# A change to a kernel

A Trainium2 kernel in Tile. Each change is traced through the code before it is run; then its result is given, and at the end why.

## The inputs

From the reference program:

~~~python
D_MODEL = 1024
BATCH = 1
SEQ = 256
DEPTH = 2
N_MIXERS = 2
CONV_WIDTH = 3
N_HEADS = 8
HEAD_DIM = 64
V_DIM = 2 * HEAD_DIM
ROPE_THETA = 500000.0
ROT_DIM = HEAD_DIM // 4
Q_BLOCK = 128
D_FF = 2816
N_EXPERTS = 8
TOP_K = 2
D_FF_EXPERT = 3584
RMS_EPS = 1e-6
N_CONV_LAYERS = (DEPTH + 1) // 2
N_ATTN_LAYERS = DEPTH // 2
kernel_name = 'hybrid_shortconv_diffattn_moe_encoder'
_drawn_inputs = setup_inputs
def setup_inputs(seed: int = 0) -> dict:
    key = jax.random.key(seed)
    ks = iter(jax.random.split(key, 32))
    D = D_MODEL
    QKV = 2 * N_HEADS * HEAD_DIM * 2 + N_HEADS * V_DIM
    def nrm(shape, scale):
        return jax.random.normal(next(ks), shape, jnp.float32) * scale
    def gain(shape):
        return 1.0 + 0.05 * jax.random.normal(next(ks), shape, jnp.float32)
    return {
        'x': jax.random.normal(next(ks), (BATCH, SEQ, D), jnp.float32),
        'positions': jnp.broadcast_to(jnp.arange(SEQ, dtype=jnp.int32), (BATCH, SEQ)),
        'norm_mix': gain((DEPTH, D)),
        'norm_ffn': gain((DEPTH, D)),
        'conv_in': nrm((N_CONV_LAYERS, D, 3 * D), D ** -0.5),
        'conv_w': nrm((N_CONV_LAYERS, CONV_WIDTH, D), CONV_WIDTH ** -0.5),
        'conv_out': nrm((N_CONV_LAYERS, D, D), D ** -0.5),
        'attn_in': nrm((N_ATTN_LAYERS, D, QKV), D ** -0.5),
        'q_norm': gain((N_ATTN_LAYERS, HEAD_DIM)),
        'k_norm': gain((N_ATTN_LAYERS, HEAD_DIM)),
        'lam_q1': nrm((N_ATTN_LAYERS, HEAD_DIM), 0.1),
        'lam_k1': nrm((N_ATTN_LAYERS, HEAD_DIM), 0.1),
        'lam_q2': nrm((N_ATTN_LAYERS, HEAD_DIM), 0.1),
        'lam_k2': nrm((N_ATTN_LAYERS, HEAD_DIM), 0.1),
        'subln': gain((N_ATTN_LAYERS, V_DIM)),
        'attn_out': nrm((N_ATTN_LAYERS, N_HEADS * V_DIM, D), (N_HEADS * V_DIM) ** -0.5),
        'ffn_w1': nrm((N_CONV_LAYERS, D, D_FF), D ** -0.5),
        'ffn_w3': nrm((N_CONV_LAYERS, D, D_FF), D ** -0.5),
        'ffn_w2': nrm((N_CONV_LAYERS, D_FF, D), D_FF ** -0.5),
        'router': nrm((N_ATTN_LAYERS, D, N_EXPERTS), D ** -0.5),
        'moe_w1': nrm((N_ATTN_LAYERS, N_EXPERTS, D, D_FF_EXPERT), D ** -0.5),
        'moe_w3': nrm((N_ATTN_LAYERS, N_EXPERTS, D, D_FF_EXPERT), D ** -0.5),
        'moe_w2': nrm((N_ATTN_LAYERS, N_EXPERTS, D_FF_EXPERT, D), D_FF_EXPERT ** -0.5),
    }
def setup_inputs(seed=0):
    import zlib
    import numpy as np
    out = dict(_drawn_inputs(seed))
    spreads = {}
    factors = {'lam_q1': 3.224, 'lam_k1': 8.0, 'lam_q2': 2.744, 'lam_k2': 5.128}
    for name, (base, spread) in spreads.items():
        noise = np.random.default_rng([zlib.crc32(name.encode()), seed]).standard_normal(out[name].shape)
        drawn = base * np.exp(spread * noise) if base else spread * noise
        out[name] = jnp.asarray(drawn.astype(out[name].dtype))
    for name, factor in factors.items():
        out[name] = (out[name] * factor).astype(out[name].dtype)
    return out
~~~

## The kernel

This version passes the check below.

~~~python
import math
from contextlib import ExitStack
import numpy as np
import concourse.bass as bass
import concourse.tile as tile
from concourse import mybir
from concourse.bass import ds
from concourse._compat import with_exitstack
F32 = mybir.dt.float32
F32R = mybir.dt.float32r
I32 = mybir.dt.int32
BF16 = mybir.dt.bfloat16
AF = mybir.ActivationFunctionType
OP = mybir.AluOpType
AX = mybir.AxisListType
ET = mybir.EngineType
PSUM = bass.MemoryType.PSUM
P = 128
D = 1024
KD = D // P
NT = 256
NB = NT // P
DFF = 2816
KF = DFF // P
NE = 8
DFE = 3584
KE = DFE // P
NH = 8
HD = 64
ROT = 16
THETA = 500000.0
EPS = 1e-6
LAMBDA_INIT = 0.8 - 0.6 * math.exp(-0.3 * 1)
UNIT = 2048
HALF = UNIT // 2
RAW = 8
SPL = 3
GB = 4
HB = 1
def _round12(v):
    m, e = math.frexp(v)
    return math.ldexp(round(m * 4096.0), e - 12)
def _turn_parts(n):
    from fractions import Fraction
    pi = Fraction(3141592653589793238462643383279502884197169399375105820974944592307816406286,
                  10 ** 75)
    c = 1 / (2 * pi)
    out = []
    for _ in range(n):
        v = _round12(float(c))
        out.append(v)
        c -= Fraction(v)
    return out
@with_exitstack
def kernel_body(ctx: ExitStack, tc: tile.TileContext, x_in, positions, norm_mix, norm_ffn, conv_in,
                       conv_w, conv_out, attn_in, q_norm, k_norm, lam_q1, lam_k1, lam_q2, lam_k2, subln,
                       attn_out, ffn_w1, ffn_w3, ffn_w2, router, moe_w1, moe_w3, moe_w2, out):
    nc = tc.nc
    V, S, T = nc.vector, nc.scalar, nc.tensor
    const = ctx.enter_context(tc.tile_pool(name="const", bufs=1))
    small = ctx.enter_context(tc.tile_pool(name="small", bufs=2))
    rawp = ctx.enter_context(tc.tile_pool(name="raw", bufs=RAW))
    splp = ctx.enter_context(tc.tile_pool(name="spl", bufs=2 * SPL))
    work = ctx.enter_context(tc.tile_pool(name="work", bufs=2))
    psum = ctx.enter_context(tc.tile_pool(name="psum", bufs=4, space=PSUM))
    def mm_bank(name="mm"):
        return psum.tile([P, 512], F32, name=name, tag="mm", bufs=4)
    def yd_bank(name="yd"):
        return psum.tile([P, 512], F32, name=name, tag="yd", bufs=2)
    def tp_bank(name="tp"):
        return psum.tile([P, 512], F32, name=name, tag="tp", bufs=2)
    def tok(b):
        return slice(b * P, (b + 1) * P)
    def bcast(ap, off, n):
        return bass.AP(tensor=ap.tensor, offset=ap.offset + off, ap=[[0, P], [1, n]])
    def split(hi, lo, src):
        S.activation(hi, src, AF.Copy)
        V.tensor_tensor(lo, src, hi.bitcast(F32), op=OP.subtract)
    class Stream:
        def __init__(self, units):
            self.units = units
            self.raw = {}
            self.spl = {}
            self.nd = 0
            self.ns = 0
            self.done = 0
        def dma_to(self, j):
            while self.nd <= min(j, len(self.units) - 1):
                src, nk, nf = self.units[self.nd]
                r = rawp.tile([P, UNIT], F32, name="raw", tag="raw")
                nc.sync.dma_start(r[:, :nk * nf].rearrange("p (k f) -> p k f", k=nk), src)
                self.raw[self.nd] = r
                self.nd += 1
        def split_to(self, j):
            while self.ns <= min(j, len(self.units) - 1):
                i = self.ns
                self.dma_to(i)
                _, nk, nf = self.units[i]
                n = nk * nf // 2
                r = self.raw.pop(i)
                parts = []
                for h in range(2):
                    hi = splp.tile([P, HALF], F32R, name="whi", tag="whi")
                    lo = splp.tile([P, HALF], F32R, name="wlo", tag="wlo")
                    split(hi[:, :n], lo[:, :n], r[:, h * n:(h + 1) * n])
                    parts.append([t[:, :n].rearrange("p (k f) -> p k f", k=nk // 2) for t in (hi, lo)])
                self.spl[i] = parts
                self.ns += 1
                self.dma_to(i + RAW)
        def get(self, i):
            self.split_to(i)
            return self.spl[i]
        def release(self, ahead=SPL):
            self.spl.pop(self.done)
            self.done += 1
            self.split_to(self.done - 1 + ahead)
    def cols(w, c0, cw, k0, nk):
        return (w[k0 * P:(k0 + nk) * P, c0:c0 + cw].rearrange("(k p) f -> p k f", p=P), nk, cw)
    def down_units(w, k0, k1):
        return [cols(w, 0, D, k, 2) for k in range(k0, k1, 2)]
    ci, co = conv_in[0], conv_out[0]
    f1, f3, f2 = ffn_w1[0], ffn_w3[0], ffn_w2[0]
    ai, ao = attn_in[0], attn_out[0]
    units = []
    for j in range(4):
        for part in (1, 2, 0):
            units.append(cols(ci, part * D + j * 256, 256, 0, KD))
    units += down_units(co, 0, KD)
    FCH = [(c0, min(512, DFF - c0)) for c0 in range(0, DFF, 512)]
    FPARTS = [(0, 3), (3, len(FCH))]
    for n0, n1 in FPARTS:
        for c0, cw in FCH[n0:n1]:
            nk = min(KD, UNIT // cw)
            for w in (f1, f3):
                for k0 in range(0, KD, nk):
                    units.append(cols(w, c0, cw, k0, nk))
        units += down_units(f2, 4 * n0, min(4 * n1, KF))
    for c0 in (0, 1024, 2048, 512, 1536, 2560):
        for k0 in (0, 4):
            units.append(cols(ai, c0, 512, k0, 4))
    units += down_units(ao, 0, KD)
    ECH = DFE // 512
    def expert_units(w1, w3, w2):
        us = []
        for n in range(ECH):
            for w in (w1, w3):
                for k0 in (0, 4):
                    us.append(cols(w, n * 512, 512, k0, 4))
            if n >= 1:
                us += down_units(w2, 4 * n - 4, 4 * n)
        return us + down_units(w2, KE - 4, KE)
    for e in range(NE):
        units += expert_units(moe_w1[0, e], moe_w3[0, e], moe_w2[0, e])
    st = Stream(units)
    x = const.tile([P, NB, D], F32)
    xf = x_in.rearrange("o (b p) d -> (o b) p d", p=P)
    outf = out.rearrange("o (b p) d -> (o b) p d", p=P)
    gains = {}
    def load_gain(key, ap, row):
        g = work.tile([P, D], F32, name="gain", tag="gain", bufs=1)
        nc.gpsimd.dma_start(g, bcast(ap, row * D, D))
        gains[key] = g
    phases = ctx.enter_context(ExitStack())
    hp = phases.enter_context(tc.tile_pool(name="hp", bufs=1))
    ph1 = ctx.enter_context(ExitStack())
    p1 = ph1.enter_context(tc.tile_pool(name="p1", bufs=1))
    jp = p1.tile([P, P], I32)
    nc.gpsimd.iota(jp, pattern=[[1, P]], base=0, channel_multiplier=-1)
    ident = const.tile([P, P], F32)
    V.tensor_scalar(ident, jp, 0.0, None, op0=OP.is_equal)
    nc.sync.dma_start(x[:, 0, :], xf[0])
    nc.sync.dma_start(x[:, 1, :], xf[1])
    load_gain("conv", norm_mix, 0)
    st.dma_to(0)
    rows = p1.tile([24, P], F32)
    nc.sync.dma_start(rows, conv_w.rearrange("o l (k p) -> (o l k) p", p=P))
    posi = p1.tile([P, NB], I32)
    nc.sync.dma_start(posi, positions.rearrange("o (b p) -> p (o b)", p=P))
    rows2 = p1.tile([3 + KD, P], F32)
    for c in range(2):
        nc.sync.dma_start(rows2[0:1, c * HD:(c + 1) * HD], q_norm)
        nc.sync.dma_start(rows2[1:2, c * HD:(c + 1) * HD], k_norm)
    nc.sync.dma_start(rows2[2:3, :], subln)
    nc.sync.dma_start(rows2[3:3 + KD, :], norm_ffn[1:2].rearrange("l (k p) -> (l k) p", p=P))
    grot = p1.tile([P, 2, ROT], F32)
    lams = p1.tile([P, 4, HD], F32)
    nc.sync.dma_start(grot[:, 0, :], bcast(q_norm, 0, ROT))
    nc.sync.dma_start(grot[:, 1, :], bcast(k_norm, 0, ROT))
    for i, a in enumerate((lam_q1, lam_k1, lam_q2, lam_k2)):
        nc.sync.dma_start(lams[:, i, :], bcast(a, 0, HD))
    rsb = p1.tile([P, KD, NE], F32)
    nc.sync.dma_start(rsb, router[0].rearrange("(k p) e -> p k e", p=P))
    st.dma_to(RAW - 1)
    warm = const.tile([P, 1], F32)
    V.memset(warm, 0.0)
    S.activation(warm, warm, AF.Silu)
    slot1 = const.tile([P, P], F32)
    nc.gpsimd.iota(slot1, pattern=[[1, P]], base=1, channel_multiplier=0, allow_small_or_imprecise_dtypes=True)
    jme = p1.tile([P, NE, NE], F32)
    nc.gpsimd.iota(jme, pattern=[[-1, NE], [1, NE]], base=0, channel_multiplier=0,
                   allow_small_or_imprecise_dtypes=True)
    lower = const.tile([P, NE, NE], F32)
    tri = const.tile([P, P], BF16)
    ones = const.tile([P, P], BF16)
    def rsqrt(m, n):
        def t_(name, dt=F32):
            return small.tile([P, n], dt, name=name, tag=f"{name}{n}")
        yi = t_("ry", I32)
        V.tensor_scalar(yi, m.bitcast(I32), -0.5, float(0x5f3759df), op0=OP.mult, op1=OP.add)
        y = yi.bitcast(F32)
        def times(out, a, c, y):
            if n == 1:
                V.scalar_tensor_tensor(out, a, c, y, op0=OP.mult if c is m else OP.add, op1=OP.mult)
            elif c is m:
                V.tensor_tensor(out, a, m, op=OP.mult)
                V.tensor_tensor(out, out, y, op=OP.mult)
            else:
                V.scalar_tensor_tensor(out, a, c, y, op0=OP.add, op1=OP.mult)
        r, p, q, y1 = t_("rt"), t_("rp"), t_("rq"), t_("rz")
        times(r, y, m, y)
        V.tensor_scalar(p, r, 0.375, -1.25, op0=OP.mult, op1=OP.add)
        V.tensor_tensor(q, p, r, op=OP.mult)
        times(y1, q, 1.875, y)
        r, p, y2 = t_("rt"), t_("rp"), t_("rz")
        times(r, y1, m, y1)
        V.tensor_scalar(p, r, -0.5, 1.5, op0=OP.mult, op1=OP.add)
        V.tensor_tensor(y2, p, y1, op=OP.mult)
        return y2
    ys = {}
    def squares(b, i, y, ss):
        c = slice(i * 512, (i + 1) * 512)
        S.activation(y[:, c], x[:, b, c], AF.Square, scale=D ** -0.5, accum_out=ss[:, i:i + 1])
    def norm_begin():
        return work.tile([P, D], F32, name="y", tag="y"), small.tile([P, 2], F32, name="ss", tag="ss")
    def norm_end(b, key, y, ss):
        m = small.tile([P, 1], F32, name="ms", tag="ms")
        V.tensor_scalar(m, ss[:, 0:1], ss[:, 1:2], EPS, op0=OP.add, op1=OP.add)
        rstd = rsqrt(m, 1)
        for i in range(2):
            c = slice(i * 512, (i + 1) * 512)
            V.scalar_tensor_tensor(y[:, c], x[:, b, c], rstd, gains[key][:, c], op0=OP.mult, op1=OP.mult)
        ys[b] = y
        return rstd
    def norm_pre(b, key):
        y, ss = norm_begin()
        for i in range(2):
            squares(b, i, y, ss)
        return norm_end(b, key, y, ss)
    def transpose4(src, c0=0):
        tp = tp_bank()
        for c in range(4):
            T.transpose(tp[:, c * P:(c + 1) * P], src[:, (c0 + c) * P:(c0 + c + 1) * P], ident)
        return tp.rearrange("p (c t) -> p c t", c=4)
    def norm_T(b, hh, hl):
        for q in range(2):
            c = slice(4 * q, 4 * q + 4)
            split(hh[:, c, tok(b)], hl[:, c, tok(b)], transpose4(ys[b], 4 * q))
    def proj(outs, xt, w, tsl, first, last, c0=0, cw=None):
        cw = cw or w[0][0].shape[2] // len(outs)
        nk = w[0][0].shape[1]
        for h, (hi, lo) in enumerate(w):
            for kk in range(nk):
                xh, xl, c = xt(h * nk + kk)
                a, l = xh[:, c, tsl], xl[:, c, tsl]
                for i, o in enumerate(outs):
                    T.matmul(o, lhsT=a, rhs=hi[:, kk, c0 + i * cw:c0 + (i + 1) * cw], start=first and h + kk == 0, stop=False)
                for i, o in enumerate(outs):
                    T.matmul(o, lhsT=a, rhs=lo[:, kk, c0 + i * cw:c0 + (i + 1) * cw], start=False, stop=False)
                for i, o in enumerate(outs):
                    T.matmul(o, lhsT=l, rhs=hi[:, kk, c0 + i * cw:c0 + (i + 1) * cw], start=False,
                             stop=last and h == 1 and kk == nk - 1)
    def whole(xh, xl, k0=0):
        return lambda k: (xh, xl, k0 + k)
    def chunked(tiles, k0):
        return lambda k: (*tiles[(k0 + k) // 4], (k0 + k) % 4)
    def order(n, lead_in, lead_out):
        lead_out = min(lead_out, n - lead_in)
        seq = []
        for i0, i1, step in ((0, lead_in, lead_in), (lead_in, n - lead_out, 1), (n - lead_out, n, lead_out)):
            for i in range(i0, i1, max(step, 1)):
                for b in range(NB):
                    seq += [(b, j) for j in range(i, i + step)]
        return seq
    def add_x(b, banks, halves=(0, 1)):
        for i in halves:
            bank = banks[i]
            V.tensor_tensor(x[:, b, i * 512:(i + 1) * 512], bank, x[:, b, i * 512:(i + 1) * 512], op=OP.add)
    class Down:
        def __init__(self, u0, nu, xt):
            self.u0, self.nu, self.xt = u0, nu, xt
            self.banks = {}
        def step(self, b, i):
            if i == 0:
                f = yd_bank if b == 0 else mm_bank
                self.banks[b] = [f("yd0"), f("yd1")]
            proj(self.banks[b], self.xt(2 * i), st.get(self.u0 + i), tok(b), i == 0, i == self.nu - 1)
            if i == self.nu - 1:
                add_x(b, self.banks[b])
            if b == NB - 1:
                st.release()
        def last(self, b, n, then=lambda half: None):
            for half in range(2):
                for i in range(self.nu - n, self.nu):
                    proj([self.banks[b][half]], self.xt(2 * i), st.get(self.u0 + i), tok(b), i == 0,
                         i == self.nu - 1, half * 512, 512)
                    if half == 1 and b == NB - 1 and i < self.nu - 1:
                        st.release()
                add_x(b, self.banks[b], (half,))
                then(half)
            if b == NB - 1:
                st.release()
    def hpair():
        return (hp.tile([P, KD, NT], F32R, name="hh", tag="hh"), hp.tile([P, KD, NT], F32R, name="hl", tag="hl"))
    later = prepare_attention(dict(nc=nc, V=V, S=S, T=T, const=const, p1=p1, posi=posi, grot=grot, lams=lams, rows2=rows2,
                                   ident=ident, tp_bank=tp_bank, rsb=rsb, jme=jme, lower=lower, jp=jp, tri=tri,
                                   ones=ones), got := {})
    def spare(n):
        for _ in range(n):
            next(later, None)
    with ph1:
        hh, hl = hpair()
        for b in range(NB):
            norm_pre(b, "conv")
        for b in range(NB):
            norm_T(b, hh, hl)
        st.split_to(SPL - 1)
        load_gain("ffn", norm_ffn, 0)
        tpc = tp_bank()
        T.transpose(tpc[:, 0:24], rows, ident[:24, :24])
        cw_col = const.tile([P, 24], F32)
        V.tensor_copy(cw_col, tpc[:, 0:24])
        def gtile():
            return (p1.tile([P, 4, NT], F32R, name="gh", tag="gh", bufs=GB),
                    p1.tile([P, 4, NT], F32R, name="gl", tag="gl", bufs=GB))
        def cproj(u):
            parts = st.get(u)
            bank = mm_bank()
            for m in range(2):
                o = bank[:, m * NT:(m + 1) * NT]
                for k in range(KD):
                    hi, lo = parts[k // 4]
                    w = hi[:, k % 4, m * P:(m + 1) * P]
                    T.matmul(o, lhsT=w, rhs=hh[:, k, :], start=k == 0, stop=False)
                    T.matmul(o, lhsT=w, rhs=hl[:, k, :], start=False, stop=False)
                    T.matmul(o, lhsT=lo[:, k % 4, m * P:(m + 1) * P], rhs=hh[:, k, :], start=False,
                             stop=k == KD - 1)
            st.release()
            return bank
        zt = {}
        for j in range(4):
            pc = cproj(3 * j)
            csb = work.tile([P, 512], F32, name="csb", tag="w0")
            S.activation(csb, pc, AF.Copy)
            spare(2)
            pv = cproj(3 * j + 1)
            u = p1.tile([P, 2, NT + 2], F32, name="u", tag="u")
            V.memset(u[:, :, 0:1], 0.0)
            V.memset(u[:, :, NT + 1:NT + 2], 0.0)
            V.tensor_tensor(u[:, :, 1:NT + 1], pv.rearrange("p (m t) -> p m t", m=2),
                            csb.rearrange("p (m t) -> p m t", m=2), op=OP.mult)
            cv = work.tile([P, 2, NT], F32, name="cv", tag="w1")
            for m in range(2):
                wc = [cw_col[:, jj * 8 + 2 * j + m:jj * 8 + 2 * j + m + 1] for jj in range(3)]
                V.tensor_scalar(cv[:, m, :], u[:, m, 0:NT], wc[0], None, op0=OP.mult)
                for jj in (1, 2):
                    V.scalar_tensor_tensor(cv[:, m, :], u[:, m, jj:jj + NT], wc[jj], cv[:, m, :],
                                           op0=OP.mult, op1=OP.add)
            spare(2)
            pb = cproj(3 * j + 2)
            z = work.tile([P, 2, NT], F32, name="z", tag="w0")
            V.tensor_tensor(z, pb.rearrange("p (m t) -> p m t", m=2), cv, op=OP.mult)
            if j % 2 == 0:
                zt[j // 2] = gtile()
            c = slice(2 * (j % 2), 2 * (j % 2) + 2)
            split(zt[j // 2][0][:, c, :], zt[j // 2][1][:, c, :], z)
            spare(2)
        u0 = 12
        def finish(dn, seq, key, nxt, hh, hl):
            for n, (b, i) in enumerate(seq):
                if b < HB and i >= dn.nu - 3:
                    if i == dn.nu - 1:
                        dn.last(b, 3)
                else:
                    dn.step(b, i)
                if i == dn.nu - 1:
                    norm_pre(b, key)
                    if b == 0:
                        norm_T(0, hh, hl)
                    else:
                        load_gain(*nxt)
        hh, hl = hpair()
        finish(Down(u0, 4, lambda k0: chunked(zt, k0)), order(4, 1, 3), "ffn", ("attn", norm_mix, 1), hh, hl)
        u0 += 4
        for part, (n0, n1) in enumerate(FPARTS):
            seq = []
            for n in range(n0, n1):
                nk = min(KD, UNIT // FCH[n][1])
                seq += [(n, which, k0, nk) for which in (1, 3) for k0 in range(0, KD, nk)]
            hb, s1b, gt = {}, {}, {}
            def ffn_unit(b, i):
                n, which, k0, nk = seq[i]
                cw = FCH[n][1]
                if k0 == 0:
                    hb[b] = mm_bank(f"h{which}")
                o = hb[b][:, :cw]
                proj([o], whole(hh, hl, k0), st.get(u0 + i), tok(b), k0 == 0, k0 + nk == KD)
                if b == NB - 1:
                    st.release()
                if k0 + nk < KD:
                    return
                if which == 1:
                    s1b[b] = work.tile([P, 512], F32, name="s1", tag="w0")
                    S.activation(s1b[b][:, :cw], o, AF.Silu)
                    return
                g = work.tile([P, 512], F32, name="g", tag="w1")
                V.tensor_tensor(g[:, :cw], o, s1b[b][:, :cw], op=OP.mult)
                m = cw // P
                tp = tp_bank()
                for c in range(m):
                    T.transpose(tp[:, c * P:(c + 1) * P], g[:, c * P:(c + 1) * P], ident)
                if n not in gt:
                    gt[n] = gtile()
                split(gt[n][0][:, :m, tok(b)], gt[n][1][:, :m, tok(b)],
                      tp[:, :cw].rearrange("p (c t) -> p c t", c=m))
            for j, (b, i) in enumerate(order(len(seq), SPL if part == 0 else 0, 0)):
                if part == 0 and j == 2:
                    norm_T(1, hh, hl)
                ffn_unit(b, i)
                spare(1)
            u0 += len(seq)
            k0, k1 = 4 * n0, min(4 * n1, KF)
            nu = (k1 - k0) // 2
            dn = Down(u0, nu, lambda k, k0=k0, gt=gt: chunked(gt, k0 + k))
            if part == 0:
                for b, i in order(nu, 0, 0):
                    dn.step(b, i)
                    spare(2)
            else:
                hh, hl = hpair()
                finish(dn, order(nu, 0, SPL), "attn", ("moe", norm_ffn, 1), hh, hl)
            u0 += nu
        spare(1000)
    rope_q, rope_k, gcol2, neglam, gsub, rg = got["all"]
    with ExitStack() as ph:
        p2 = ph.enter_context(tc.tile_pool(name="p2", bufs=1))
        qT = p2.tile([P, NH, NT], F32, name="qT")
        kz = p2.tile([P, NH, 2, NT], F32, name="kz", tag="kz")
        nc.gpsimd.memset(kz[0:HD, :, 1, :], 0.0)
        nc.gpsimd.memset(kz[HD:P, :, 0, :], 0.0)
        vt = {}
        qkb, qkn, ssd = {}, {}, {}
        qkv = [("q", 0), ("k", 0), ("v", 0), ("q", 1), ("k", 1), ("v", 1)]
        def qk_unit(b, i):
            name, j = qkv[i // 2]
            if i % 2 == 0:
                qkb[b, name, j] = mm_bank("qkv")
            bank = qkb[b, name, j]
            proj([bank], whole(hh, hl, 4 * (i % 2)), st.get(u0 + i), tok(b), i % 2 == 0, i % 2 == 1)
            if b == NB - 1:
                st.release()
            if i % 2 == 0:
                return
            if name == "v":
                if j == 0:
                    vt[b] = work.tile([P, D], F32, name="vt", tag="y")
                S.activation(vt[b][:, j * 512:(j + 1) * 512], bank, AF.Copy)
                return
            if (name, b) == ("q", 0):
                ssd[j] = small.tile([P, 32], F32, name="ss32", tag="ss32")
            t = p2.tile([P, 8, HD], F32, name="qkn", tag="t2k", bufs=6)
            S.activation(t.rearrange("p a d -> p (a d)"), bank, AF.Copy)
            sq = work.tile([P, 8, HD], F32, name="sq", tag="w0")
            S.activation(sq.rearrange("p a d -> p (a d)"), bank, AF.Square, scale=HD ** -0.5)
            o = 16 * b + (0 if name == "q" else 8)
            V.tensor_reduce(ssd[j][:, o:o + 8], sq, axis=AX.X, op=OP.add)
            qkn[b, name, j] = t
        def qk_norm(j):
            m = small.tile([P, 32], F32, name="m32", tag="m32")
            V.tensor_scalar(m, ssd[j], EPS, None, op0=OP.add)
            rstd = rsqrt(m, 32)
            H = ROT // 2
            for b in range(NB):
                for nm, o, (c, s) in (("q", 16 * b, rope_q), ("k", 16 * b + 8, rope_k)):
                    t = qkn[b, nm, j]
                    V.tensor_tensor(t, t, rstd[:, o:o + 8].unsqueeze(2).to_broadcast([P, 8, HD]), op=OP.mult)
                    r = p2.tile([P, 8, ROT], F32, name="rot", tag="rot")
                    rs = p2.tile([P, 8, ROT], F32, name="rots", tag="rots")
                    V.tensor_tensor(r, t[:, :, 0:ROT], c[:, b, None, :].to_broadcast([P, 8, ROT]), op=OP.mult)
                    V.tensor_tensor(rs[:, :, 0:H], t[:, :, H:ROT], s[:, b, None, 0:H].to_broadcast([P, 8, H]),
                                    op=OP.mult)
                    V.tensor_tensor(rs[:, :, H:ROT], t[:, :, 0:H], s[:, b, None, H:ROT].to_broadcast([P, 8, H]),
                                    op=OP.mult)
                    V.tensor_tensor(t[:, :, 0:ROT], r, rs, op=OP.add)
        def qk_T(b, j):
            h = slice(4 * j, 4 * j + 4)
            tv = transpose4(qkn.pop((b, "q", j)).rearrange("p a d -> p (a d)"))
            S.activation(qT[:, h, tok(b)], tv, AF.Copy, scale=gcol2[:, 0:1])
            tv = transpose4(qkn.pop((b, "k", j)).rearrange("p a d -> p (a d)"))
            for c in range(2):
                r = slice(c * HD, (c + 1) * HD)
                S.activation(kz[r, h, c, tok(b)], tv[r], AF.Copy, scale=gcol2[r, 1:2])
        steps = [(b, h) for h0 in (0, 4) for b in range(NB) for h in range(h0, h0 + 4)]
        av, pr, an, osb, oss = {}, {}, {}, {}, {}
        def scores(i):
            b, h = steps[i]
            sc = mm_bank("sc")
            T.matmul(sc, lhsT=qT[:, h, tok(b)], rhs=kz[:, h].rearrange("p c k -> p (c k)"), start=True, stop=True)
            s3 = sc.rearrange("p (c k) -> p c k", c=2)
            nmx = small.tile([P, 2], F32, name="nmx", tag="nmx")
            V.tensor_reduce(nmx, s3, axis=AX.X, op=OP.max, negate=True)
            p = p2.tile([P, 2, NT], F32, name="p", tag="t2k", bufs=6)
            sm = small.tile([P, 2], F32, name="sm", tag="sm", bufs=4)
            for c in range(2):
                S.activation(p[:, c, :], s3[:, c, :], AF.Exp, bias=nmx[:, c:c + 1], accum_out=sm[:, c:c + 1])
            pr[i] = (p, sm)
        def weigh(i):
            p, sm = pr.pop(i)
            r = small.tile([P, 2], F32, name="r", tag="r", bufs=4)
            V.reciprocal(r, sm)
            w = small.tile([P, 1], F32, name="w", tag="w")
            V.scalar_tensor_tensor(w, r[:, 1:2], sm[:, 0:1], neglam, op0=OP.mult, op1=OP.mult)
            a = p2.tile([P, NT], F32, name="a", tag="a", bufs=2)
            V.scalar_tensor_tensor(a, p[:, 1, :], w, p[:, 0, :], op0=OP.mult, op1=OP.add)
            an[i] = (a, r)
        def weights_T(i):
            a, r = an.pop(i)
            tp = tp_bank()
            for kb in range(NB):
                T.transpose(tp[:, kb * P:(kb + 1) * P], a[:, kb * P:(kb + 1) * P], ident)
            aT = p2.tile([P, NT], F32, name="aT", tag="aT", bufs=2)
            S.activation(aT, tp[:, :NT], AF.Copy)
            av[i] = (aT, r, tp)
        def attend(i):
            b, h = steps[i]
            aT, r, tp = av.pop(i)
            o = tp[:, NT:2 * NT]
            for kb in range(NB):
                T.matmul(o[:, :P], lhsT=aT[:, kb * P:(kb + 1) * P], rhs=vt[kb][:, h * P:(h + 1) * P],
                         start=kb == 0, stop=kb == NB - 1)
            q, c = b, h // 4
            if h % 4 == 0:
                osb[b, c] = work.tile([P, 4, P], F32, name="osb", tag="w1")
                oss[b, c] = small.tile([P, 4], F32, name="os", tag="os")
            ob = osb[b, c]
            S.activation(ob[:, h % 4, :], o[:, :P], AF.Copy, scale=r[:, 0:1])
            S.activation(o[:, P:2 * P], ob[:, h % 4, :], AF.Square, accum_out=oss[b, c][:, h % 4:h % 4 + 1])
            if h % 4 == 3:
                m = small.tile([P, 4], F32, name="m4", tag="m4")
                V.tensor_scalar(m, oss[b, c], 1.0 / P, EPS, op0=OP.mult, op1=OP.add)
                rstd = rsqrt(m, 4)
                V.tensor_tensor(ob, ob, rstd.unsqueeze(2).to_broadcast([P, 4, P]), op=OP.mult)
        def o_T(b, q):
            tv = transpose4(osb.pop((b, q)).rearrange("p c e -> p (c e)"))
            o = oh[:, 4 * q:4 * q + 4, tok(b)]
            S.activation(o, tv, AF.Copy, scale=gsub)
            V.scalar_tensor_tensor(ol[:, 4 * q:4 * q + 4, tok(b)], tv, gsub, o.bitcast(F32), op0=OP.mult,
                                   op1=OP.subtract)
        def step(i):
            weights_T(i)
            if i + 1 < 16:
                weigh(i + 1)
            for n in (i + 2,):
                if n < 16:
                    scores(n)
            if i >= 1:
                attend(i - 1)
        for j, (b, i) in enumerate(order(6, SPL, 0)):
            if j == 2:
                norm_T(1, hh, hl)
            qk_unit(b, i)
            if (b, i) == (1, 3):
                qk_norm(0)
        qk_unit(0, 6)
        qk_unit(1, 6)
        qk_T(0, 0)
        qk_T(1, 0)
        scores(0)
        scores(1)
        weigh(0)
        for j, (b, i) in enumerate(order(5, 0, 0)):
            qk_unit(b, i + 7)
            if (b, i + 7) == (1, 9):
                qk_norm(1)
            if 1 <= j < 7:
                step(j - 1)
        u0 += 12
        oh, ol = hpair()
        o_T(0, 0)
        qk_T(0, 1)
        qk_T(1, 1)
        down = Down(u0, 4, lambda k0: whole(oh, ol, k0))
        for i in range(6, 16):
            step(i)
            if i == 9:
                o_T(1, 0)
            if i == 13:
                o_T(0, 1)
        attend(15)
        for i in range(3):
            down.step(0, i)
        down.step(1, 0)
        down.step(0, 3)
        o_T(1, 1)
        rstds = {}
        xt = p2.tile([P, NH, 2, NT], F32, name="xt", tag="kz").rearrange("p h c k -> p (h c k)")
        logit = const.tile([P, NB, NE], F32, name="logit")
        sel1 = const.tile([P, NB, NE], F32, name="sel1")
        sel = const.tile([P, NB, NE], BF16, name="sel")
        lgs, nrm = {}, {}
        def route_half(b, q):
            if q == 0:
                lgs[b] = yd_bank("lg")
                nrm[b] = norm_begin()
            lg = lgs[b]
            o = (b * KD + 4 * q) * P
            S.activation(xt[:, o:o + 512].rearrange("p (c t) -> p c t", c=4),
                         transpose4(x[:, b, :], 4 * q), AF.Copy)
            squares(b, q, *nrm[b])
            for k in range(4 * q, 4 * q + 4):
                o = (b * KD + k) * P
                T.matmul(lg[:, :NE], lhsT=xt[:, o:o + P], rhs=rg[:, k, :], start=k == 0, stop=k == KD - 1)
        def rank_block(b):
            V.tensor_copy(logit[:, b, :], lgs[b][:, :NE])
            lj = logit[:, b, None, :].to_broadcast([P, NE, NE])
            le = logit[:, b, :].unsqueeze(2).to_broadcast([P, NE, NE])
            gt = small.tile([P, NE, NE], F32, name="gt", tag="gt", bufs=2)
            eq = small.tile([P, NE, NE], F32, name="eq", tag="eq", bufs=2)
            V.tensor_tensor(eq, lj, le, op=OP.is_equal)
            V.tensor_tensor(gt, lj, le, op=OP.is_gt)
            V.tensor_tensor(eq, eq, lower, op=OP.mult)
            V.tensor_tensor(gt, gt, eq, op=OP.add)
            rank = small.tile([P, NE], F32, name="rank", tag="rank", bufs=2)
            V.tensor_reduce(rank, gt, axis=AX.X, op=OP.add)
            V.tensor_scalar(sel[:, b, :], rank, 1.5, None, op0=OP.is_lt)
            V.tensor_scalar(sel1[:, b, :], rank, 0.5, None, op0=OP.is_lt)
        for q in range(2):
            route_half(0, q)
        rank_block(0)
        rstds[0] = norm_end(0, "moe", *nrm[0])
        down.last(1, 3, lambda q: route_half(1, q))
        rank_block(1)
        rstds[1] = norm_end(1, "moe", *nrm[1])
        u0 += 4
    phases.close()
    p3 = ctx.enter_context(tc.tile_pool(name="p3", bufs=1))
    hm = ys
    def bc(t):
        return t.unsqueeze(2).to_broadcast([P, NB, NE])
    def small2(name):
        return p3.tile([P, NB], F32, name=name)
    def small8(name):
        return p3.tile([P, NB, NE], F32, name=name)
    pp = tp_bank("pos")
    T.matmul(pp[:, 0:NE], lhsT=tri, rhs=sel[:, 0, :], start=True, stop=True)
    T.matmul(pp[:, NE:2 * NE], lhsT=ones, rhs=sel[:, 0, :], start=True, stop=False)
    T.matmul(pp[:, NE:2 * NE], lhsT=tri, rhs=sel[:, 1, :], start=False, stop=True)
    posm = small8("posm")
    V.scalar_tensor_tensor(posm, pp[:, :2 * NE].rearrange("p (b e) -> p b e", b=NB), 1.0, sel, op0=OP.add,
                           op1=OP.mult)
    def one_hot(e, slots):
        pe = p3.tile([P, NB, P], F32, name="pe", tag="pe", bufs=2)
        for b in range(NB):
            V.tensor_scalar(pe[:, b, :], slots, posm[:, b, e:e + 1], None, op0=OP.is_equal)
        return pe
    def gather(pe):
        xh = p3.tile([P, KD, P], F32R, name="xh", tag="xh", bufs=2)
        xl = p3.tile([P, KD, P], F32R, name="xl", tag="xl", bufs=2)
        for q in range(2):
            tp = tp_bank()
            for c in range(4):
                k = 4 * q + c
                for b in range(NB):
                    T.matmul(tp[:, c * P:(c + 1) * P], lhsT=hm[b][:, k * P:(k + 1) * P], rhs=pe[:, b, :],
                             start=b == 0, stop=b == NB - 1)
            split(xh[:, 4 * q:4 * q + 4, :], xl[:, 4 * q:4 * q + 4, :], tp.rearrange("p (c t) -> p c t", c=4))
        return xh, xl
    comb = small8("comb")
    def gates():
        m1, m2 = small2("m1"), small2("m2")
        V.tensor_reduce(m1, logit, axis=AX.X, op=OP.max)
        rest = small8("rest")
        V.scalar_tensor_tensor(rest, sel1, -3.0e38, logit, op0=OP.mult, op1=OP.add)
        V.tensor_reduce(m2, rest, axis=AX.X, op=OP.max)
        dm = small2("dm")
        V.tensor_tensor(dm, m2, m1, op=OP.subtract)
        e2 = small2("e2")
        for b in range(NB):
            S.activation(e2[:, b:b + 1], dm[:, b:b + 1], AF.Exp, scale=rstds[b])
        g1 = small2("g1")
        V.tensor_scalar(g1, e2, 1.0, None, op0=OP.add)
        V.reciprocal(g1, g1)
        g2 = small2("g2")
        V.tensor_tensor(g2, e2, g1, op=OP.mult)
        sel2 = small8("sel2")
        V.tensor_tensor(sel2, sel, sel1, op=OP.subtract)
        V.tensor_tensor(comb, sel1, bc(g1), op=OP.mult)
        V.tensor_tensor(sel2, sel2, bc(g2), op=OP.mult)
        V.tensor_tensor(comb, comb, sel2, op=OP.add)
    cmaxi = p3.tile([P, 1], I32, name="cmaxi")
    def count_max():
        cn = tp_bank("cnt")
        for b in range(NB):
            T.matmul(cn[:, :NE], lhsT=ones, rhs=sel[:, b, :], start=b == 0, stop=b == NB - 1)
        cmax = p3.tile([P, 1], F32, name="cmax")
        V.tensor_reduce(cmax, cn[:, :NE], axis=AX.X, op=OP.max)
        V.tensor_copy(cmaxi, cmax)
    def route_back(pe, e):
        tp = tp_bank()
        for b in range(NB):
            T.transpose(tp[:, b * P:(b + 1) * P], pe[:, b, :], ident)
        for b in range(NB):
            T.matmul(tp[:, NB * P:NB * P + 1], lhsT=pe[:, b, :], rhs=comb[:, b, e:e + 1], start=b == 0,
                     stop=b == NB - 1)
        pT = p3.tile([P, NT], F32R, name="pT", tag="pT", bufs=2)
        S.activation(pT, tp[:, :NT], AF.Copy)
        gate = p3.tile([P, 1], F32, name="gate", tag="gate", bufs=2)
        V.tensor_copy(gate, tp[:, NT:NT + 1])
        return pT, gate
    def expert(s, u0, xh, xl, hooks=()):
        hooks = dict(hooks)
        full = slice(0, P)
        gt = {}
        u = u0
        yb = []
        def after():
            s.release()
            if u - u0 in hooks:
                hooks[u - u0]()
        def down(n):
            nonlocal u
            if n == 0:
                yb.extend([yd_bank("y0"), yd_bank("y1")])
            for i in range(2):
                proj(yb, chunked(gt, 4 * n + 2 * i), s.get(u), full, n + i == 0, (n, i) == (ECH - 1, 1))
                u += 1
                after()
        for n in range(ECH):
            h1, h3 = mm_bank("h1"), mm_bank("h3")
            for which, bank in ((1, h1), (3, h3)):
                for half in range(2):
                    proj([bank], whole(xh, xl, 4 * half), s.get(u), full, half == 0, half == 1)
                    u += 1
                    if which == 1 and half == 1:
                        s1 = work.tile([P, 512], F32, name="s1", tag="w0")
                        S.activation(s1, h1, AF.Silu)
                    if which == 3 and half == 1:
                        g = work.tile([P, 512], F32, name="g", tag="w1")
                        V.tensor_tensor(g, h3, s1, op=OP.mult)
                        gt[n] = (p3.tile([P, 4, P], F32R, name="gh3", tag="gh", bufs=3),
                                 p3.tile([P, 4, P], F32R, name="gl3", tag="gl", bufs=3))
                        split(*gt[n], transpose4(g))
                    after()
            if n >= 1:
                down(n - 1)
        down(ECH - 1)
        return u, yb
    def scale_y(yb, gate):
        yh = p3.tile([P, D], F32R, name="yh", tag="yh")
        yl = p3.tile([P, D], F32R, name="yl", tag="yl")
        for i in range(2):
            c = slice(i * 512, (i + 1) * 512)
            S.activation(yh[:, c], yb[i], AF.Copy, scale=gate)
            V.scalar_tensor_tensor(yl[:, c], yb[i], gate, yh[:, c].bitcast(F32), op0=OP.mult, op1=OP.subtract)
        return yh, yl
    def scatter(pT, yh, yl, b, bank_of=yd_bank, store=False):
        for i in range(2):
            c = slice(i * 512, (i + 1) * 512)
            bank = bank_of("sct")
            T.matmul(bank, lhsT=pT[:, tok(b)], rhs=yh[:, c], start=True, stop=False)
            T.matmul(bank, lhsT=pT[:, tok(b)], rhs=yl[:, c], start=False, stop=True)
            V.tensor_tensor(x[:, b, c], bank, x[:, b, c], op=OP.add)
            if store:
                nc.sync.dma_start(outf[b][:, c], x[:, b, c])
    pe = one_hot(0, slot1)
    xh, xl = gather(pe)
    last = None
    for e in range(NE):
        box = {}
        def back(b, last=last):
            if last is not None:
                scatter(*last, b)
        def early(e=e):
            if e == 0:
                gates()
                count_max()
        def hot(e=e, pe=pe):
            box["back"] = route_back(pe, e)
            if e + 1 < NE:
                box["pe"] = one_hot(e + 1, slot1)
        def ahead(e=e):
            if e + 1 < NE:
                box["x"] = gather(box["pe"])
        u0, yb = expert(st, u0, xh, xl, {1: early, 2: lambda: back(0), 4: lambda: back(1), 30: hot, 33: ahead})
        pT, gate = box["back"]
        yh, yl = scale_y(yb, gate)
        last = (pT, yh, yl)
        if e + 1 < NE:
            pe, (xh, xl) = box["pe"], box["x"]
    for b in range(NB):
        scatter(*last, b, mm_bank, store=True)
    flag = nc.values_load(cmaxi[0:1, 0:1], min_val=0, max_val=NT)
    with tc.If(flag > P):
        slots = p3.tile([P, P], F32, name="slots2")
        V.tensor_scalar(slots, slot1, float(P), None, op0=OP.add)
        with tc.For_i(0, NE, 1) as ei:
            w1e = moe_w1[0, ds(ei, 1)].rearrange("o k f -> (o k) f")
            w3e = moe_w3[0, ds(ei, 1)].rearrange("o k f -> (o k) f")
            w2e = moe_w2[0, ds(ei, 1)].rearrange("o k f -> (o k) f")
            s2 = Stream(expert_units(w1e, w3e, w2e))
            pe2 = one_hot(0, slots)
            xh2, xl2 = gather(pe2)
            pT2, gate2 = route_back(pe2, 0)
            _, yb2 = expert(s2, 0, xh2, xl2)
            yh2, yl2 = scale_y(yb2, gate2)
            for b in range(NB):
                scatter(pT2, yh2, yl2, b)
            for t in (posm, comb):
                sh = p3.tile([P, NB, NE], F32, name="sh", tag="sh")
                V.tensor_copy(sh, t)
                V.tensor_copy(t[:, :, 0:NE - 1], sh[:, :, 1:NE])
        for b in range(NB):
            nc.sync.dma_start(outf[b], x[:, b, :])
def prepare_attention(g, got):
    nc, V, S, T = g["nc"], g["V"], g["S"], g["T"]
    rsb, jme, lower, jp, tri, ones = (g[n] for n in ("rsb", "jme", "lower", "jp", "tri", "ones"))
    p1, const, posi, grot, lams, rows2 = g["p1"], g["const"], g["posi"], g["grot"], g["lams"], g["rows2"]
    H = ROT // 2
    freq = p1.tile([P, H], F32, name="freq")
    for i in range(H):
        V.memset(freq[:, i:i + 1], float(np.float32(THETA ** (-2 * i / ROT))))
    yield
    posf = p1.tile([P, NB], F32, name="posf")
    V.tensor_copy(posf, posi)
    yield
    def t16(name):
        return p1.tile([P, NB, H], F32, name=name)
    ang = t16("ang")
    V.tensor_tensor(ang, posf.unsqueeze(2).to_broadcast([P, NB, H]),
                    freq[:, None, :].to_broadcast([P, NB, H]), op=OP.mult)
    yield
    a1r = p1.tile([P, NB, H], F32R, name="a1r")
    V.tensor_copy(a1r, ang)
    yield
    a1 = a1r.bitcast(F32)
    a2 = t16("a2")
    V.tensor_tensor(a2, ang, a1, op=OP.subtract)
    turns = t16("turns")
    V.memset(turns, 0.0)
    yield
    it = p1.tile([P, NB, H], I32, name="it")
    ft, r = t16("ft"), t16("r")
    def whole(t):
        V.tensor_copy(it, t)
        yield
        V.tensor_copy(ft, it)
        yield
        V.tensor_tensor(t, t, ft, op=OP.subtract)
        yield
    for c in _turn_parts(6):
        for a in (a1, a2):
            V.tensor_scalar(r, a, c, None, op0=OP.mult)
            yield
            yield from whole(r)
            V.tensor_tensor(turns, turns, r, op=OP.add)
            yield
    yield from whole(turns)
    def wrap(t):
        V.tensor_scalar(ft, t, 0.5, None, op0=OP.is_gt)
        yield
        V.tensor_tensor(t, t, ft, op=OP.subtract)
        yield
        V.tensor_scalar(ft, t, -0.5, None, op0=OP.is_lt)
        yield
        V.tensor_tensor(t, t, ft, op=OP.add)
        yield
    yield from wrap(turns)
    ct = t16("ct")
    V.tensor_scalar(ct, turns, 0.25, None, op0=OP.add)
    yield
    yield from wrap(ct)
    sin, cos = t16("sin"), t16("cos")
    S.activation(sin, turns, AF.Sin, scale=2 * math.pi)
    S.activation(cos, ct, AF.Sin, scale=2 * math.pi)
    yield
    yield
    tabs = []
    for i in range(2):
        c = const.tile([P, NB, ROT], F32, name=f"cos{i}")
        s = const.tile([P, NB, ROT], F32, name=f"sin{i}")
        ga = grot[:, i, None, 0:H].to_broadcast([P, NB, H])
        gb = grot[:, i, None, H:ROT].to_broadcast([P, NB, H])
        V.tensor_tensor(c[:, :, 0:H], cos, ga, op=OP.mult)
        V.tensor_tensor(c[:, :, H:ROT], cos, gb, op=OP.mult)
        V.scalar_tensor_tensor(s[:, :, 0:H], sin, -1.0, gb, op0=OP.mult, op1=OP.mult)
        V.tensor_tensor(s[:, :, H:ROT], sin, ga, op=OP.mult)
        tabs.append((c, s))
        yield
    V.memset(rows2[0:2, 0:ROT], 1.0)
    V.memset(rows2[0:2, HD:HD + ROT], 1.0)
    V.tensor_scalar(rows2[0:1, :], rows2[0:1, :], HD ** -0.5, None, op0=OP.mult)
    yield
    tp = g["tp_bank"]()
    R = rows2.shape[0]
    T.transpose(tp[:, 0:R], rows2, g["ident"][:R, :R])
    gcol2 = const.tile([P, R], F32, name="gcol2")
    V.tensor_copy(gcol2, tp[:, 0:R])
    yield
    rg = const.tile([P, KD, NE], F32, name="rg")
    V.tensor_tensor(rg, rsb, gcol2[:, 3:R].unsqueeze(2).to_broadcast([P, KD, NE]), op=OP.mult)
    yield
    V.tensor_scalar(lower, jme, 0.0, None, op0=OP.is_lt)
    yield
    V.tensor_scalar(tri, jp, 0.0, None, op0=OP.is_gt)
    yield
    V.memset(ones, 1.0)
    yield
    gsub = const.tile([P, 1], F32, name="gsub")
    V.tensor_scalar(gsub, gcol2[:, 2:3], 1.0 - LAMBDA_INIT, None, op0=OP.mult)
    yield
    lj = p1.tile([P, HD], F32, name="lj")
    ls = p1.tile([P, 2], F32, name="ls")
    for i in range(2):
        V.scalar_tensor_tensor(lj, lams[:, 2 * i, :], 1.0, lams[:, 2 * i + 1, :], op0=OP.mult, op1=OP.mult,
                               accum_out=ls[:, i:i + 1])
        yield
    le = p1.tile([P, 2], F32, name="le")
    S.activation(le, ls, AF.Exp)
    neglam = const.tile([P, 1], F32, name="neglam")
    V.tensor_tensor(neglam, le[:, 1:2], le[:, 0:1], op=OP.subtract)
    yield
    V.tensor_scalar(neglam, neglam, -LAMBDA_INIT, None, op0=OP.add)
    got["all"] = (tabs[0], tabs[1], gcol2, neglam, gsub, rg)
    yield
_INS = ['x', 'positions', 'norm_mix', 'norm_ffn', 'conv_in', 'conv_w', 'conv_out', 'attn_in', 'q_norm', 'k_norm',
        'lam_q1', 'lam_k1', 'lam_q2', 'lam_k2', 'subln', 'attn_out', 'ffn_w1', 'ffn_w3', 'ffn_w2', 'router',
        'moe_w1', 'moe_w3', 'moe_w2']
_OUTS = [((1, 256, 1024), 'float32')]
def kernel(**inputs):
    import concourse.bacc as _bacc
    import concourse.tile as _tile
    from concourse import mybir as _mybir
    from concourse.bass_utils import run_bass_kernel_spmd as _run
    nc = _bacc.Bacc("TRN2", target_bir_lowering=False, num_devices=1)
    arrays, args = {}, []
    for name in _INS:
        a = np.ascontiguousarray(inputs[name])
        arrays[f"in_{name}_dram"] = a
        args.append(nc.dram_tensor(f"in_{name}_dram", a.shape, _mybir.dt.from_np(a.dtype), kind="ExternalInput").ap())
    for i, (shape, dtype) in enumerate(_OUTS):
        dt = _mybir.dt.from_np(np.dtype(dtype))
        args.append(nc.dram_tensor(f"out_{i}_dram", shape, dt, kind="ExternalOutput").ap())
    with _tile.TileContext(nc) as tc:
        kernel_body(tc, *args)
    r = _run(nc, [arrays], core_ids=[0])
    return r.results[0]["out_0_dram"]
~~~

## The check

Each version is built for the chip and then run in the instruction-level simulator with its race detector on. The run must end, and the outputs must be finite and agree with the reference within bounds. A version can fail by a data race, a semaphore race, a deadlock, NaN or inf, wrong values, a read of memory that it has not written, or a refusal by the build. The simulator fills memory that was never written with NaN and refuses most reads of bytes that still belong to an earlier tile. Tile gives a tile its slot at its first write; tiles of one tag take their slots in the order in which the code first writes them, while other ready work may be reordered; a deadlock over slots is found when the kernel is built. The race detector takes semaphore waits and drains, with what follows from them, as order. Queue order serves between TensorE's matmuls and transposes, except in the row-tile case below; on another engine it does not order a compute instruction's write after an earlier compute instruction's read, whatever the distance. It also counts as data races, when nothing orders them, two engines on one PSUM bank and 32-partition quadrant, reads included; two matmuls from different row tiles of one tiling mode into one bank and quadrant; and two Pool instructions in which different Q7 cores both read or both write the same 16 partitions, the cores being counted from each operand's start partition. A wait on an engine's compute instruction covers its earlier compute instructions. Most reads of SBUF or PSUM bytes last written under another tensor's name are refused, padding included.

## Change 1, to the kernel above

~~~diff
--- before.py
+++ after.py
@@ -232,20 +232,19 @@
         S.activation(y[:, c], x[:, b, c], AF.Square, scale=D ** -0.5, accum_out=ss[:, i:i + 1])
     def norm_begin():
         return work.tile([P, D], F32, name="y", tag="y"), small.tile([P, 2], F32, name="ss", tag="ss")
-    def norm_end(b, key, y, ss):
+    def rstd_of(ss):
         m = small.tile([P, 1], F32, name="ms", tag="ms")
         V.tensor_scalar(m, ss[:, 0:1], ss[:, 1:2], EPS, op0=OP.add, op1=OP.add)
-        rstd = rsqrt(m, 1)
+        return rsqrt(m, 1)
+    def norm_pre(b, key):
+        y, ss = norm_begin()
+        for i in range(2):
+            squares(b, i, y, ss)
+        rstd = rstd_of(ss)
         for i in range(2):
             c = slice(i * 512, (i + 1) * 512)
             V.scalar_tensor_tensor(y[:, c], x[:, b, c], rstd, gains[key][:, c], op0=OP.mult, op1=OP.mult)
         ys[b] = y
-        return rstd
-    def norm_pre(b, key):
-        y, ss = norm_begin()
-        for i in range(2):
-            squares(b, i, y, ss)
-        return norm_end(b, key, y, ss)
     def transpose4(src, c0=0):
         tp = tp_bank()
         for c in range(4):
@@ -619,6 +618,8 @@
             for k in range(4 * q, 4 * q + 4):
                 o = (b * KD + k) * P
                 T.matmul(lg[:, :NE], lhsT=xt[:, o:o + P], rhs=rg[:, k, :], start=k == 0, stop=k == KD - 1)
+            c = slice(q * 512, (q + 1) * 512)
+            V.tensor_tensor(nrm[b][0][:, c], x[:, b, c], gains["moe"][:, c], op=OP.mult)
         def rank_block(b):
             V.tensor_copy(logit[:, b, :], lgs[b][:, :NE])
             lj = logit[:, b, None, :].to_broadcast([P, NE, NE])
@@ -635,15 +636,18 @@
             V.tensor_scalar(sel1[:, b, :], rank, 0.5, None, op0=OP.is_lt)
         for q in range(2):
             route_half(0, q)
-        rank_block(0)
-        rstds[0] = norm_end(0, "moe", *nrm[0])
-        down.last(1, 3, lambda q: route_half(1, q))
+        def routing(half):
+            route_half(1, half)
+            if half == 0:
+                rank_block(0)
+                rstds[0] = rstd_of(nrm[0][1])
+        down.last(1, 3, routing)
+        rstds[1] = rstd_of(nrm[1][1])
         rank_block(1)
-        rstds[1] = norm_end(1, "moe", *nrm[1])
         u0 += 4
     phases.close()
     p3 = ctx.enter_context(tc.tile_pool(name="p3", bufs=1))
-    hm = ys
+    hm = [nrm[b][0] for b in range(NB)]
     def bc(t):
         return t.unsqueeze(2).to_broadcast([P, NB, NE])
     def small2(name):
@@ -657,10 +661,13 @@
     posm = small8("posm")
     V.scalar_tensor_tensor(posm, pp[:, :2 * NE].rearrange("p (b e) -> p b e", b=NB), 1.0, sel, op0=OP.add,
                            op1=OP.mult)
-    def one_hot(e, slots):
+    def one_hot(e, slots, scale=None):
         pe = p3.tile([P, NB, P], F32, name="pe", tag="pe", bufs=2)
         for b in range(NB):
-            V.tensor_scalar(pe[:, b, :], slots, posm[:, b, e:e + 1], None, op0=OP.is_equal)
+            if scale:
+                V.tensor_scalar(pe[:, b, :], slots, posm[:, b, e:e + 1], scale[b], op0=OP.is_equal, op1=OP.mult)
+            else:
+                V.tensor_scalar(pe[:, b, :], slots, posm[:, b, e:e + 1], None, op0=OP.is_equal)
         return pe
     def gather(pe):
         xh = p3.tile([P, KD, P], F32R, name="xh", tag="xh", bufs=2)
@@ -771,8 +778,10 @@
             V.tensor_tensor(x[:, b, c], bank, x[:, b, c], op=OP.add)
             if store:
                 nc.sync.dma_start(outf[b][:, c], x[:, b, c])
+    xh, xl = gather(one_hot(0, slot1, rstds))
+    for b in range(NB):
+        S.activation(hm[b], hm[b], AF.Copy, scale=rstds[b])
     pe = one_hot(0, slot1)
-    xh, xl = gather(pe)
     last = None
     for e in range(NE):
         box = {}
~~~

### Trace

1. Inventory of the diff, in order.
- `norm_end` becomes `rstd_of(ss)` (tag `ms`, plus the `rsqrt` tags `ry1`, `rt1`, `rp1`, `rq1`, `rz1`). `norm_pre` absorbs the scaling.
- `route_half` gains a VectorE product `x * gains["moe"]` into half of the `y` tile.
- `rank_block(0)` and the first `rstd_of` move into `routing(0)`. `rstd_of` for block 1 precedes `rank_block(1)`.
- `hm` becomes the unscaled tiles `nrm[b][0]`.
- `one_hot` takes an optional `scale`, used as a second per-partition scalar.
- Before the experts: a scaled one-hot and its gather, then an in-place `S.activation(hm[b], hm[b], AF.Copy, scale=rstds[b])`, then a plain one-hot.

2. `norm_pre` for the first three norms. The order is the same: two squares, sum, `rsqrt`, two products, `ys[b] = y`. Callers ignore the returned value. Nothing differs.

3. New product in `route_half`. `squares(b, q, ...)` writes `y[:, c]` on ScalarE as scratch, and then VectorE writes the same columns. That is a write after a write across engines on one tile, so Tile places the semaphore. `x[:, b, c]` has been updated by `add_x` before `then(half)`. `gains["moe"]` was loaded in the last FFN `finish`, at `load_gain(*nxt)` for b = 1, and no other gain load follows. All operands are fp32 in SBUF and start at partition 0. Both halves of both tiles are written before the gather.

4. PSUM in the `routing` callback. `lgs[0]` and `lgs[1]` take the two `yd` slots after `add_x(0)` has read the banks of block 0. `down.last(1, ...)` accumulates in `mm` banks. Moving `rank_block(0)` past `route_half(1, 0)` keeps `lgs[0]` alive longer, but `lgs[1]` sits in the other slot and nobody asks for a third `yd` bank before the experts. That fits.

5. Operands of `one_hot` with scale: `posm[:, b, e:e+1]` and `rstds[b]` are both fp32 `[P, 1]`, so the two pointer scalars share a dtype. (slot == pos) * rstd gives rstd or 0. The gather then sums x·gain·rstd over tokens, the right value for expert 0. Afterwards `hm[b]` is scaled in place for experts 1 to 7. The arithmetic is sound.

6. Lifetime of `rstds`. In `rsqrt`, `y1` is `t_("rz")` and `y2` is again `t_("rz")`, tag `rz1` for n = 1, and pool `small` has `bufs=2`. The last two calls make four tiles: A = y1 of block 0, B = y2 of block 0 (`rstds[0]`), C = y1 of block 1, E = y2 of block 1 (`rstds[1]`). A takes one slot and B the other. A is free after `V.tensor_tensor(y2, p, y1)`, so C takes A's slot. E is first written by the instruction that reads C, so C cannot be free yet. E must therefore take B's slot, which requires every reader of B to have finished.

7. How does the kernel before the change get past this? There B is read by the two products of `norm_end(0)`, ahead of E, and by `S.activation(e2[:, 0:1], dm[:, 0:1], AF.Exp, scale=rstds[0])` in `gates`. That activation is written later in the code, but its inputs come from `logit` and `sel1`, neither of which needs E. `m1`, `rest`, `m2`, `dm` and `e2` have their own `p3` tags. The scheduler can pull them ahead while E waits, B is released, and E proceeds. The constant 2 is thus consistent with a passing kernel, on the condition that no reader of B depends on E.

8. Readers of B after the change: (i) `one_hot(0, slot1, rstds)` at b = 0; (ii) `S.activation(hm[0], hm[0], AF.Copy, scale=rstds[0])`; (iii) the `e2` activation at b = 0.
For (i): it needs `posm`, which comes from `sel` of both blocks by way of `pp`. `rank_block(1)` uses no rstd, so (i) can run. Reader (iii) is as in step 7.

9. Reader (ii): does it depend on E? It overwrites `hm[0]`, so it must wait for all earlier reads of `hm[0]`. These are the gather's matmuls `lhsT=hm[b][:, k * P:(k + 1) * P]` with b = 0, for k = 0 to 7. The loop by hand in the bank for q = 0:
- c = 0, b = 0: reads `hm[0]` and `pe[:, 0, :]`, `start=True`. Runnable.
- c = 0, b = 1: reads `pe[:, 1, :]`, `start=False`. `pe[:, 1, :]` is written with `scale[1]`, which is `rstds[1]`, that is E. It waits for E.
- c = 1, b = 0: reads `hm[0]`, `start=True`, same 2 KiB bank.
- The middle trip q = 0, c = 3 and the last trip q = 1, c = 3, b = 0 have the same form, each behind the b = 1 matmul of the column group before it.

10. Could the b = 0 matmuls all be issued ahead of the b = 1 ones, letting (ii) finish without E? The Trainium skill's PSUM page states that a `first_mm` matmul clears the written bits of the whole bank over the quadrants it writes. Taking c = 1, b = 0 ahead of c = 0, b = 1 would turn the latter's addition into an overwrite. TensorE instructions on one bank of one tile are kept in queue order, so c = 1, b = 0 stands behind c = 0, b = 1, and hence behind E. If such a reordering were permitted, the result would be wrong sums on a chip, and not a pass.

11. The cycle: E needs the slot of B; B is released only after (ii); (ii) waits for the gather matmul c = 1, b = 0 and later ones; these wait for c = 0, b = 1; that one waits for `pe[:, 1, :]`; and that is computed from E. No instruction outside the ring frees an `rz1` slot, since C is held by the very instruction that writes E. The ring is static and independent of timing.

12. Could an earlier slot of `rz1` be spare? Every call takes two tiles from two slots, and the tiles of earlier norms are released long before. With B and C live the tag is full.

13. Remaining places. The `pe` tag has two buffers: the scaled one-hot, then `pe`, then expert 1's. `xh` and `xl` have two each. Reads of `hm[0]` by later gathers come after its in-place scaling. No further fault shows there.

14. Weighing. The arithmetic, operand rules and PSUM use hold. The slot cycle on `rz1` arises on every schedule that respects TensorE order within a bank, and it is met when the kernel is built, before any value exists. The forecast is a deadlock over slots.

Verdict before the run: it deadlocks (chance of passing: 5 in 100).

### Result

The version deadlocked.

~~~text
DeadlockException: Deadlock detected!
Tile whi_4250 (needed by I-4252, InstActivation from kernel.py::77) is waiting for a slot of tag 'whi' (without tag= or offset=, a tile's tag is its name) of pool 'spl' (bufs=6); all of that tag's slots are held by whi_4107, whi_4111, whi_4123, whi_4127, whi_4152, whi_4156.
Tile rz_4176 (needed by I-4179, InstTensorTensor from kernel.py::227) is waiting for a slot of tag 'rz1' of pool 'small' (bufs=2); all of that tag's slots are held by rz_4097, rz_4169.
Tile pe_5013 (needed by I-5014, InstTensorScalarPtr from kernel.py::670) is waiting for a slot of tag 'pe' (without tag= or offset=, a tile's tag is its name) of pool 'p3' (bufs=2); all of that tag's slots are held by pe_4204, pe_4233.
Tile cnt_4281 (needed by I-4282, InstMatmult from kernel.py::710) is waiting for a slot of tag 'tp' of pool 'psum' (bufs=2); all of that tag's slots are held by tp_4209, tp_4220.
Tile raw_4258 (needed by I-4259, InstDMACopy from kernel.py::91) is waiting for a slot of tag 'raw' (without tag= or offset=, a tile's tag is its name) of pool 'raw' (bufs=8); all of that tag's slots are held by raw_3315, raw_3400, raw_3558, raw_3593, raw_3984, raw_4115, raw_4131, raw_4160.
If the tiles on a line above must be live at the same time, raise bufs= for their tag or give some of them another tag.
  line 961, in kernel: with _tile.TileContext(nc) as tc:
~~~

## Trying a fix

Step 11's ring, set out in steps 6 and 9: `rz_4176` is E, `rz_4097` likely B and `rz_4169` likely C, both slots of `rz1`. The tags `pe`, `tp`, `whi` and `raw` likely queue behind it. A third `rz1` slot lets E be written while B lives.

~~~diff
--- before.py
+++ after.py
@@ -205,5 +205,5 @@
     def rsqrt(m, n):
         def t_(name, dt=F32):
-            return small.tile([P, n], dt, name=name, tag=f"{name}{n}")
+            return small.tile([P, n], dt, name=name, tag=f"{name}{n}", bufs=3 if (name, n) == ("rz", 1) else 2)
         yi = t_("ry", I32)
         V.tensor_scalar(yi, m.bitcast(I32), -0.5, float(0x5f3759df), op0=OP.mult, op1=OP.add)
~~~

With three slots, B and C keep two and E takes the third, so `pe[:, 1, :]` can be written and the gather can finish before `hm[0]` is scaled. The other tags keep two buffers. The cost is one padded `[P, 1]` tile, little even in a crowded SBUF. The remaining risk is a second fault behind the deadlock, such as the two-pointer `tensor_scalar` or rounding in the scaled one-hot; both look sound, so a pass is likely. Chance of passing: 90 in 100.

The patched version passed the check.

The run confirms that a third `rz1` slot breaks the ring, and that no second fault lay behind it for the check; the patched version was not run on a chip. The patch cures the fault, adds no order and gives up one small slot, nothing of the change. `y1` and `y2` still share two slots at `rz4` and `rz32`, where no reader of an older `y2` waits for a newer one, so nothing there needs mending.

## Why change 1 failed

The deciding rule comes from the message and the code: a slot frees only when every reader of its tile is done, so none of them may wait for the tile that must take the slot. Before change 1 the last reader of `rstds[0]` was the `AF.Exp` activation in `gates`, whose inputs need no `rstds[1]`; the slot could free before block 1's `y2` was written.

On a chip. The build stops while the instructions are being ordered, so no program exists and nothing reaches a chip.

The trace in hindsight. The forecast was right. Steps 6, 8, 9, 10 and 11 decided it, and the message prints the same tag, pool and count of two.

Step 7 assumed that the scheduler can pull the gate arithmetic ahead; the passing kernel before the change agrees with this, though no message shows the order. Step 10 rests on queue order, which, different row tiles apart, is what holds two TensorE accesses to one bank of one tile in sequence; the two held `tp` tiles and the waiting `cnt_4281` fit it. The arithmetic of step 5 is borne out within the check's bounds by the patched version, which keeps the scaled one-hot and the in-place scaling.

To carry over. When a change gives a rotating tile another reader, wherever it stands among the others, list what that reader waits for, overwrites of its target included, and check that none of it needs the tile which must take the same slot. Count intermediates sharing the tag, as `y1` and `y2` did here.
